# A change to a kernel

A Trainium2 kernel in Tile. Each change is traced through the code before it is run; then its result is given, and at the end why.

## The inputs

From the reference program:

~~~python
D_MODEL = 1024
BATCH = 1
SEQ = 256
DEPTH = 2
N_A_LAYERS = DEPTH // 2
N_B_LAYERS = DEPTH - N_A_LAYERS
HEAD_DIM = 64
N_HEADS_A = D_MODEL // HEAD_DIM
WIDTH_A = N_HEADS_A * HEAD_DIM
DECAY_LORA = 64
ICLR_LORA = 64
N_HEADS_B = D_MODEL // HEAD_DIM
WIDTH_B = N_HEADS_B * HEAD_DIM
MOBA_BLOCK = 256
MOBA_TOPK = 3
QUERY_CHUNK = 16
ROPE_THETA = 500000.0
ROPE_DIM = HEAD_DIM // 4
RMS_EPS = 1e-6
GN_EPS = 64e-5
NEG = -1e30
kernel_name = "yoco_rwkv7_moba_hybrid"
_drawn_inputs = setup_inputs
def setup_inputs(seed: int = 0) -> dict:
    key = jax.random.key(seed)
    ks = jax.random.split(key, 24)
    D, NA, NB_ = D_MODEL, N_A_LAYERS, N_B_LAYERS
    in_a = 4 * WIDTH_A + DECAY_LORA + ICLR_LORA
    nrm = jax.random.normal
    return {
        "x": nrm(ks[0], (BATCH, SEQ, D), jnp.float32),
        "norm_a": 1.0 + 0.02 * nrm(ks[1], (NA, D), jnp.float32),
        "mu_a": jax.random.uniform(ks[2], (NA, 6, D), jnp.float32),
        "w_in_a": nrm(ks[3], (NA, D, in_a), jnp.float32) * D ** -0.5,
        "w0_a": jax.random.uniform(ks[4], (NA, D), jnp.float32, -5.0, 0.0),
        "w2_a": nrm(ks[5], (NA, DECAY_LORA, D), jnp.float32) * 0.5 * DECAY_LORA ** -0.5,
        "a0_a": 0.1 * nrm(ks[6], (NA, D), jnp.float32),
        "a2_a": nrm(ks[7], (NA, ICLR_LORA, D), jnp.float32) * 0.5 * ICLR_LORA ** -0.5,
        "kk_a": 0.85 + 0.05 * nrm(ks[8], (NA, D), jnp.float32),
        "ka_a": 1.0 + 0.05 * nrm(ks[9], (NA, D), jnp.float32),
        "rk_a": 0.1 * nrm(ks[10], (NA, N_HEADS_A, HEAD_DIM), jnp.float32),
        "gn_w_a": 1.0 + 0.02 * nrm(ks[11], (NA, D), jnp.float32),
        "gn_b_a": 0.02 * nrm(ks[12], (NA, D), jnp.float32),
        "w_out_a": nrm(ks[13], (NA, WIDTH_A, D), jnp.float32) * WIDTH_A ** -0.5,
        "norm_kv": 1.0 + 0.02 * nrm(ks[14], (D,), jnp.float32),
        "w_kv": nrm(ks[15], (D, 2 * WIDTH_B), jnp.float32) * D ** -0.5,
        "k_norm": 1.0 + 0.02 * nrm(ks[16], (HEAD_DIM,), jnp.float32),
        "norm_b": 1.0 + 0.02 * nrm(ks[17], (NB_, D), jnp.float32),
        "w_in_b": nrm(ks[18], (NB_, D, 2 * WIDTH_B), jnp.float32) * D ** -0.5,
        "q_norm_b": 1.0 + 0.02 * nrm(ks[19], (NB_, HEAD_DIM), jnp.float32),
        "w_out_b": nrm(ks[20], (NB_, WIDTH_B, D), jnp.float32) * WIDTH_B ** -0.5,
    }
def setup_inputs(seed=0):
    import zlib
    import numpy as np
    out = dict(_drawn_inputs(seed))
    spreads = {}
    factors = {'norm_a': 2.817,
     'w2_a': 4.331,
     'kk_a': 4.387,
     'gn_w_a': 6.696,
     'gn_b_a': 6.624,
     'norm_kv': 8.0,
     'k_norm': 8.0,
     'norm_b': 8.0,
     'q_norm_b': 8.0}
    for name, (base, spread) in spreads.items():
        noise = np.random.default_rng([zlib.crc32(name.encode()), seed]).standard_normal(out[name].shape)
        drawn = base * np.exp(spread * noise) if base else spread * noise
        out[name] = jnp.asarray(drawn.astype(out[name].dtype))
    for name, factor in factors.items():
        out[name] = (out[name] * factor).astype(out[name].dtype)
    return out
~~~

## The kernel

This version passes the check below. Parts that the changes do not touch are left out, as marked.

~~~python
import heapq
import math
from collections import deque
from contextlib import ExitStack
import concourse.bass as bass
import concourse.tile as tile
from concourse import mybir
from concourse._compat import with_exitstack
F32 = mybir.dt.float32
F32R = mybir.dt.float32r
AF = mybir.ActivationFunctionType
ALU = mybir.AluOpType
AX = mybir.AxisListType
P = 128
T = 256
NB = 2
D = 1024
KT = 8
H = 16
C = 64
EC = math.exp(-0.5)
RMS_EPS = 1e-6
GN_EPS = 64e-5
NEG = -1e30
C_ID, C_STRICT, C_INCL, C_NEG, C_COS, C_SIN, C_TH, C_TRI, C_END = 0, 128, 192, 256, 640, 672, 704, 706, 834
class Event:
    def __init__(self):
        self.done, self.waiters = None, []
class Op:
    def __init__(self, eng, us, emit, alt=None, table=None, columns=0.0, banks=()):
        self.eng, self.us, self.emit, self.alt, self.table = eng, us, emit, alt, table
        self.columns, self.banks = columns, banks
class Slots:
    def __init__(self, weave, places, make, urgent=False):
        self.weave, self.places, self.make, self.urgent = weave, list(places), make, urgent
        self.waiters, self.since, self.held = [], 0.0, {}
    def wait(self, prio, resume, n):
        self.weave.seq += 1
        self.waiters.append((prio if self.urgent else 0, self.weave.seq, resume, n))
        self.waiters.sort(key=lambda w: w[:2])
    def take(self, n):
        got = []
        for _ in range(max(n, 1)):
            place = self.places.pop(0)
            got.append(self.make(place))
            self.held[tensor_name(got[-1])] = place
        return got if n else got[0]
    def give(self, tile):
        self.places.append(self.held.pop(tensor_name(tile)))
        self.since = self.weave.now
        self.weave.grant(self)
def tensor_name(x):
    return tensor_name(x[0]) if isinstance(x, list) else x.tensor.name
class Weave:
    def __init__(self):
        self.now, self.seq, self.heap = 0.0, 0, []
        self.queue = {e: [] for e in ("PE", "V", "S", "G", "D")}
        self.until = dict.fromkeys(self.queue, 0.0)
        self.table, self.parts, self.banks, self.recent = None, 0, {}, deque()
    def at(self, t, f):
        self.seq += 1
        heapq.heappush(self.heap, (t, self.seq, f))
    def spawn(self, gen, prio):
        end, last, fresh = Event(), [None], [0.0]
        self.parts += 1
        def resume(value=None, waited=False):
            if waited:
                fresh[0] = self.now + LAT
            while True:
                try:
                    w = gen.send(value)
                except StopIteration:
                    self.parts -= 1
                    self.fire(end)
                    return
# ... lines 76 to 79 left out
                    def through(op):
                        left[0] -= 1
                        if not left[0]:
                            last[0] = op.eng if len(ops) == 1 else None
                            resume()
# ... lines 85 to 105 left out
    def grant(self, slots):
        while slots.waiters and len(slots.places) >= max(slots.waiters[0][3], 1):
            _, _, resume, n = slots.waiters.pop(0)
            taken = slots.take(n)
            self.at(self.now, lambda: resume(taken, True))
    def fire(self, event):
        event.done = self.now
        for resume in event.waiters:
            self.at(self.now, lambda resume=resume: resume(waited=True))
    def submit(self, op, prio, last, fresh, through):
        self.seq += 1
        for o in (op, op.alt) if op.alt else (op,):
            ready = max(fresh, self.now + (OWN[o.eng] if last == o.eng else LAT))
            self.queue[o.eng].append((prio, self.seq, ready, o, op, through))
            self.at(ready, lambda: None)
    def cooling(self):
        while self.recent and self.recent[0][0] < self.now - WINDOW:
            self.recent.popleft()
        return sum(c for _, c in self.recent) < KEEP
    def dispatch(self):
        for eng, queue in self.queue.items():
            while self.until[eng] <= self.now + 1e-9:
                best, cooling = None, eng == "PE" and self.cooling()
                for entry in queue:
                    prio, seq, ready, o, op, _ = entry
                    if ready > self.now + 1e-9 or any(self.others(eng, b) > self.now + 1e-9 for b in o.banks):
                        continue
                    if op.alt and o is op.alt and self.backlog(op, prio) + op.us < o.us + ALT:
# ... lines 134 to 152 left out
                self.until[eng] = self.now + us
                for b in o.banks:
                    self.banks[b] = eng, self.now + us + LAT
                    self.at(self.now + us + LAT, lambda: None)
                self.at(self.now + us, lambda: None)
                self.at(self.now + us + (2.0 if eng == "D" else 0.0), lambda o=o, f=through: f(o))
    def others(self, eng, bank):
        last, t = self.banks.get(bank, (eng, 0.0))
        return 0.0 if last == eng else t
    def backlog(self, op, prio):
        return max(0.0, self.until[op.eng] - self.now) + sum(x[3].us for x in self.queue[op.eng]
                                                             if x[4] is not op and (x[0], x[1]) < (prio, 1e9) and x[2] <= self.now + 1e-9)
    def run(self):
        while self.heap:
            self.now = self.heap[0][0]
            while self.heap and self.heap[0][0] <= self.now + 1e-9:
                heapq.heappop(self.heap)[2]()
            if not (self.heap and self.heap[0][0] <= self.now + 1e-9):
                self.dispatch()
        assert not self.parts, "parts that wait for what never comes"
def size(ap):
    return math.prod(ap.shape[1:])
def banks(*aps):
    return {x.tensor.name for x in aps if hasattr(x, "tensor") and x.tensor.name.startswith(("ps", "acc"))}
def lane(eng, obj, cost):
    class Lane:
        def __getattr__(self, name):
            def make(*a, **k):
                n = max(size(x) for x in list(a) + list(k.values()) if hasattr(x, "shape"))
                us, table = cost(name, n, a, k)
                return Op(eng, us, lambda: getattr(obj, name)(*a, **k), table=table, banks=banks(*a, *k.values()))
            return make
    return Lane()
def cost_v(name, n, a, k):
    fast = name in ("tensor_copy", "tensor_scalar") and not banks(*a, *k.values())
    pointer = name == "scalar_tensor_tensor" or name == "tensor_scalar" and hasattr(a[2], "shape")
    return 0.067 + n / (1910 if fast else 960) + (0.06 if pointer else 0.0), None
def cost_s(name, n, a, k):
    func = a[2]
    table = {AF.Exp: "exp", AF.Sigmoid: "sigmoid", AF.Silu: "silu"}.get(func)
    return 0.08 + n / 1200 + (0.09 if "accum_out" in k else 0.0), table
def cost_g(name, n, a, k):
    if k.get("op") == ALU.pow:
        return 0.29 + 0.175 * n, None
    return {"memset": 0.05 + 0.00082 * n, "tensor_scalar": 0.14 + 0.0034 * n}.get(name, 0.15 + 0.0021 * n), None
@with_exitstack
def yoco(ctx, tc, consts, x, norm_a, mu_a, w_in_a, w0_a, w2_a, a0_a, a2_a, kk_a, ka_a, rk_a,
         gn_w_a, gn_b_a, w_out_a, norm_kv, w_kv, k_norm, norm_b, w_in_b, q_norm_b, w_out_b, out, dbg=None):
    nc = tc.nc
    x2, out2 = x[0], out[0]
    cp = ctx.enter_context(tc.tile_pool(name="cp", bufs=1))
    up = ctx.enter_context(tc.tile_pool(name="up", bufs=1))
    pd = ctx.enter_context(tc.tile_pool(name="pd", bufs=4, space=bass.MemoryType.PSUM))
    ps = ctx.enter_context(tc.tile_pool(name="ps", bufs=4, space=bass.MemoryType.PSUM))
    ctx.enter_context(tc.manual_schedule())
    HB = [(n, b) for n in range(2) for b in range(NB)]
    weave = Weave()
    spawn = weave.spawn
    V, S, G = lane("V", nc.vector, cost_v), lane("S", nc.scalar, cost_s), lane("G", nc.gpsimd, cost_g)
    cnt = [0]
    def nm(s):
        cnt[0] += 1
        return f"{s}{cnt[0]}"
    def T_(tag, name, shape=(P, 512), dt=F32):
        return up.tile(list(shape), dt, name=nm(name), tag=tag, bufs=1)
    def keep(shape, name):
        return cp.tile(list(shape), F32, name=nm(name))
    def places(pool, tags, shape, dt=F32, urgent=False):
        return Slots(weave, tags, lambda tag: pool.tile(list(shape), dt, name=nm(tag + "_"), tag=tag, bufs=1), urgent)
    def pairs(names, n, shape, dt):
        return Slots(weave, range(n), lambda i: [up.tile(list(shape), dt, name=nm(s + "_"), tag=f"{s}{i}", bufs=1) for s in names])
    u2 = places(up, [f"u{i}" for i in range(N_U2)], (P, 512), urgent=URGENT[0])
    bank = places(ps, [f"ps{i}" for i in range(4)], (P, 512), urgent=URGENT[1])
    accs = places(pd, [f"acc{i}" for i in range(4)], (P, 512))
    raws = places(up, [f"raw{i}" for i in range(N_RAW)], (P, 2, 512))
    bvs = places(up, [f"bv{i}" for i in range(3)], (P, 512))
    prs = places(up, [f"bv{i}" for i in range(3)] + ["xw"], (P, 384))
    zs = pairs(("zhi", "zlo"), 4, (P, 4, T), F32R)
    his = pairs(("whi", "wlo"), 3, (P, 2, 512), F32R)
    def pe(*mms):
        return Op("PE", sum(m[0] for m in mms), lambda: [m[1]() for m in mms], columns=sum(m[2] for m in mms),
                  banks=set().union(*(m[3] for m in mms)))
    def mm(dst, l, r, us, **kw):
        return us, lambda: nc.tensor.matmul(dst, l, r, **kw), size(r) * (1 if l.dtype == F32R else 4) * l.shape[0] * size(l) / P / P, banks(dst)
    def tr(dst, src, idt):
        return 0.1085, lambda: nc.tensor.transpose(dst, src, idt), 256 * src.shape[0] / P, banks(dst)
    def tr4(pt, src):
        return pe(*(tr(pt[:, i * P:(i + 1) * P], src[:, i * P:(i + 1) * P], ident) for i in range(4)))
    def dma(*pairs):
        us = sum(max(0.475, math.prod(a.shape) * 4 / 360e3 * (2 if a.shape[-1] < 128 else 1)) for a, _ in pairs)
        return Op("D", us, lambda: [nc.sync.dma_start(a, b) for a, b in pairs])
    def either(a, b):
        a.alt = b
        return a
    def copy(dst, src, scale=1.0):
        s = S.activation(dst, src, AF.Copy, scale=scale)
        v = V.tensor_copy(dst, src) if scale == 1.0 else V.tensor_scalar(dst, src, scale, None, op0=ALU.mult)
        v.us = 0.067 + size(src) / 960
        return either(s, v) if s.us < v.us else either(v, s)
    def vg(name, *a, **k):
        return either(getattr(V, name)(*a, **k), getattr(G, name)(*a, **k))
    def split(src, hi, lo, us2=None):
        yield S.activation(hi, src, AF.Copy)
        yield vg("tensor_tensor", lo, src, hi.bitcast(F32), op=ALU.subtract)
    def dump(key, ap):
        if dbg is not None and key in dbg:
            nc.sync.dma_start(dbg[key], ap)
    def bc(ap, n):
        return ap.unsqueeze(2).to_broadcast([ap.shape[0], ap.shape[1], n])
    def hs(n):
        return slice(n * 512, (n + 1) * 512)
    def heads(t):
        return t.rearrange("p (h k) -> p h k", k=64)
    def v4(t):
        return t.rearrange("p (j q k) -> p j q k", q=2, k=64)
    ev = {}
    def event(key):
        return ev.setdefault(key, Event())
    def fire(key):
        weave.fire(event(key))
    half = keep((P, 8), "half")
    nc.gpsimd.memset(half, -0.5)
    warm = keep((P, 1), "warm")
    nc.scalar.activation(warm, half[:, 0:1], AF.Tanh)
    con = keep((P, C_TRI), "con")
    xb = {(n, b): T_(f"kk{n}{b}", "x") for n, b in HB}
    vrow, vrow2 = T_("tmp", "vrow", (56, P)), T_("z1", "vrow", (16, P))
    wl = T_("ab", "wl", (P, KT, 2, 64))
    def fetch(key, *pairs):
        yield dma(*pairs)
        fire(key)
    def fetch_first(b):
        for n in range(2):
            spawn(fetch(f"x{n}{b}", (xb[n, b], x2[b * P:(b + 1) * P, hs(n)])), -3)
    fetch_first(0)
    spawn(fetch("ident", (con[:, 0:128], consts[:, 0:128])), -3)
    spawn(fetch("vrow", (vrow[0:8], norm_a[0].rearrange("(a p) -> a p", p=P)),
                (vrow[8:56], mu_a[0].rearrange("i (a p) -> (i a) p", p=P))), -3)
    fetch_first(1)
    spawn(fetch("wl", *((wl[:, :, i, :], w_in_a[0, :, c:c + 64].rearrange("(a p) f -> p a f", p=P))
                        for i, c in enumerate((1024, 3136)))), -3)
    spawn(fetch("vrow2", (vrow2[0:8], norm_kv.rearrange("(a p) -> a p", p=P)),
                (vrow2[8:16], norm_b[0].rearrange("(a p) -> a p", p=P))), -1)
    def bvec(src, n):
        t = yield bvs
        yield dma((t, bass.AP(tensor=src.tensor, offset=src.offset + n * 512, ap=[[0, P], [1, 512]])))
        return t
    ident = con[:, C_ID:C_ID + 128]
    m_strict = con[:, C_STRICT:C_STRICT + 64]
    m_incl = con[:, C_INCL:C_INCL + 64]
    m_neg = con[:, C_NEG:C_NEG + 384]
    w_th = [con[:, C_TH + i:C_TH + i + 1] for i in range(2)]
    def rsqrt(t, scale, eps):
        yield G.tensor_scalar(t, t, scale, eps, op0=ALU.mult, op1=ALU.add)
        yield G.tensor_tensor(t, t, half[:, 0:t.shape[1]], op=ALU.pow)
    vT = keep((P, 72), "vT")
    tri_r = cp.tile([P, P], F32R, name="tri_r")
    na_T, nkv_T, nb_T = vT[:, 0:8], vT[:, 56:64], vT[:, 64:72]
    quarters, loaded = [], {}
    def quarter(wap, kq, col, wide=None):
        quarters.append((wap, kq, col, wide))
        return len(quarters) - 1
    def loads():
        for i, (wap, kq, col, wide) in enumerate(quarters):
            raw = yield raws
            spawn(load(i, raw, dma((raw, wap[kq * 256:(kq + 1) * 256, col:col + 512].rearrange("(a p) f -> p a f", p=P)))), -2.5 if i == 0 else 0)
    def load(i, raw, op):
        yield op
        loaded["raw", i] = raw
        fire(f"raw{i}")
    def splits():
        for i, (_, _, _, wide) in enumerate(quarters):
            if wide is None:
                hi, lo = yield his
            else:
                pair = yield zs
                hi, lo = (t.rearrange("p a t -> p (a t)").rearrange("p (k f) -> p k f", f=512) for t in pair)
            yield event(f"raw{i}")
            raw = loaded["raw", i]
            spawn(split_quarter(i, raw, hi, lo), PR["w" if i >= 4 else "first"])
    def split_quarter(i, raw, hi, lo):
        yield from split(raw, hi, lo)
        raws.give(raw)
        loaded[i] = hi, lo
        fire(f"w{i}")
    def drop(i):
        (his if quarters[i][3] is None else zs).give(loaded[i][0])
    def products(acc, z, kq, w):
        for k2 in range(2):
            kt = kq * 2 + k2
            yield pe(*(mm(acc, z(l, kt), w[r][:, k2, :], 0.2155, start=(kt == 0 and i == 0), stop=(kt == KT - 1 and i == 2))
                       for i, (l, r) in enumerate(((0, 1), (1, 0), (0, 0)))))
    jobs = []
    def dense(label, zget, wap, col, evac, gates, wide=False, order=None, used=None):
# ... lines 347 to 376 left out
    def dense_T(label, z, wap, col, evac, gates):
        ids = [quarter(wap, kq, col) for kq in range(4)]
        def job():
# ... lines 380 to 384 left out
            for kq in range(4):
                yield event(f"w{ids[kq]}")
                w = loaded[ids[kq]]
                for k2, i in ((k2, i) for k2 in range(2) for i in range(2)):
                    kt = kq * 2 + k2
                    yield pe(*(mm(acc[i][:, j * T:(j + 1) * T], w[r][:, k2, (i * 2 + j) * P:(i * 2 + j + 1) * P], z(l, kt), 0.1092,
                                  start=(kt == 0 and m == 0 and j == 0), stop=(kt == KT - 1 and m == 2), skip_group_check=True)
                               for j in range(2) for m, (l, r) in enumerate(((0, 1), (1, 0), (0, 0)))))
                drop(ids[kq])
            for i in range(2):
# ... lines 395 to 397 left out
    def dense2(zget, wap, evac, prio, gate=None):
        first = [(kq, n, quarter(wap, kq, n * 512)) for kq in range(2) for n in range(2)]
        order = [(n, kq) for n in range(2) for kq in (2, 3)] if gate else [(n, kq) for kq in (2, 3) for n in range(2)]
        second = {k: quarter(wap, k[1], k[0] * 512, i if gate and i < 2 else None) for i, k in enumerate(order)}
        def job():
            acc = {}
# ... lines 404 to 431 left out
    def dense_jobs():
        for job in jobs:
            yield from job()
    hT = [T_(f"h{q}", "hT", (P, 4, T + 1)) for q in range(2)]
    xxT = [T_(f"h{2 + q}", "xxT", (P, 4, T + 1)) for q in range(2)]
    sw, ia, eL, enL, dL, eLT = {}, {}, {}, {}, {}, {}
    kkh, k2, alpha, M1, M2, rho, rk_b = {}, {}, {}, {}, {}, {}, {}
    zmix, places_of, kab, w2x = {}, {}, {}, {}
    bon = [keep((P, H), "bon") for b in range(NB)]
    def norm_row(b):
        ssq = keep((P, 2), "ssq")
        for n in range(2):
            yield event(f"x{n}{b}")
            yield S.activation(T_(f"bk{b * 2 + n}", "sq"), xb[n, b], AF.Square, accum_out=ssq[:, n:n + 1])
        r = keep((P, 1), "rs")
        yield V.tensor_tensor(r, ssq[:, 0:1], ssq[:, 1:2], op=ALU.add)
        yield from rsqrt(r, 1.0 / D, RMS_EPS)
        return r
    def normed(b, q, r):
        bs = slice(b * P, (b + 1) * P)
        b1 = slice(b * P + 1, (b + 1) * P + 1)
        xn = T_(f"k2{q}{b}", "xn")
        yield V.tensor_scalar(xn, xb[q, b], r, None, op0=ALU.mult)
# ... lines 455 to 458 left out
        else:
            yield [S.activation(hT[q][:, i, b1], pt[:, i * P:(i + 1) * P], AF.Copy, scale=na_T[:, 4 + i:5 + i])
                   for i in range(4)]
        bank.give(pt)
# ... lines 463 to 467 left out
    def block(b):
        r = yield from norm_row(b)
        yield event("vT")
        for q in range(2):
            spawn(normed(b, q, r), 1 + b)
    def columns(rows, o):
        n = rows.shape[0]
        pv = yield bank
        yield pe(tr(pv[:, 0:n], rows, ident[0:n, 0:n]))
        yield V.tensor_copy(vT[:, o:o + n], pv[:, 0:n])
        bank.give(pv)
    def late_gains():
        yield event("vrow2")
        yield from columns(vrow2, 56)
        fire("gains")
    def start():
        yield event("vrow")
        yield event("ident")
        yield from columns(vrow, 0)
        fire("vT")
        yield event("wl")
        wm = T_("z0", "wm", (P, KT, 2, 64))
        spawn(lora(wm), 3)
        yield [vg("tensor_tensor", wm[:, :, which, :], wl[:, :, which, :], bc(vT[:, 8 + mi * 8:16 + mi * 8], 64), op=ALU.mult)
               for which, mi in enumerate((1, 4))]
        fire("wm")
    def small_loads():
        for n in range(2):
            for which, (w_, b_) in enumerate(((w2_a, w0_a), (a2_a, a0_a))):
                t = w2x[n, which] = T_(f"nbk{n}{which}", "w2x")
                spawn(fetch(f"w2x{n}{which}", (t[0:64, :], w_[0, :, hs(n)]), (t[64:65, :], b_[:, hs(n)])), -2)
        for key, src, n in (("ka0", ka_a, 0), ("kk0", kk_a, 0), ("ka1", ka_a, 1)):
            kab[key] = yield from bvec(src, n)
            fire(key)
        tri = T_("xw", "tri", (P, P))
        yield dma((tri, consts[:, C_TRI:C_END]))
        yield V.tensor_copy(tri_r, tri)
        fire("tri")
        yield dma((con[:, 128:C_TRI], consts[:, 128:C_TRI]))
    def mixed_split(key, i, after, prio):
        for e in after:
            yield event(e)
        halves = places_of[key] = []
        zmix[key] = lambda b: lambda part, kt: halves[kt // 4][part][:, kt % 4, b * P:(b + 1) * P]
        def piece(q, ts):
            z = yield u2
            n = ts.stop - ts.start
            z = z[:, 0:2 * n].rearrange("p (a t) -> p a t", t=n)
            for a in range(2):
                kt = q * 2 + a
                t1 = slice(ts.start + 1, ts.stop + 1)
                yield V.scalar_tensor_tensor(z[:, a, :], xxT[kt // 4][:, kt % 4, t1], vT[:, 8 + i * 8 + kt:9 + i * 8 + kt],
                                             hT[kt // 4][:, kt % 4, t1], op0=ALU.mult, op1=ALU.add)
# ... lines 521 to 525 left out
        if key in SINGLE:
            for _ in range(2):
                halves.append((yield zs))
            blocks_ = [slice(b * P, (b + 1) * P) for b in range(NB)]
            ends = []
            for b, ts in enumerate(blocks_):
                for q in range(2):
                    yield event(f"xx{b}{q}")
                    ends += [spawn(piece(q * 2 + a, ts), prio + b * 0.4 + (q * 2 + a) * 0.1) for a in range(2)]
        else:
            ends = []
            for q in range(4):
                if q % 2 == 0:
                    halves.append((yield zs))
                ends.append(spawn(piece(q, slice(0, T)), prio + q * 0.1))
        fire("at " + key)
        for e in ends:
            yield e
        fire("z" + key)
    def low_rank(b, wm, pl):
        for src, w, key in ((hT, wl, "hT"), (xxT, wm, "xx")):
            if w is wm:
                yield event("wm")
            for q in range(2):
                yield event(f"{key}{b}{q}")
                yield pe(*(mm(pl[:, 0:P], w[:, kt].rearrange("p u f -> p (u f)"),
                              src[q][:, kt % 4, b * P + 1:(b + 1) * P + 1], 0.214,
                              start=(w is wl and kt == 0), stop=(w is wm and kt == KT - 1)) for kt in range(q * 4, q * 4 + 4)))
        fire(f"lora{b}")
    def lora(wm):
        pls = []
        for b in range(NB):
            pls.append((yield bank))
        for b in range(NB):
            spawn(low_rank(b, wm, pls[b]), 3)
        for b in range(NB):
            yield event(f"lora{b}")
        tl = []
        for which in range(2):
            t = T_(f"bk{2 + which}", "tl", (65, T))
            yield G.memset(t[64:65, :], 1.0)
            for b in range(NB):
                yield S.activation(t[0:64, b * P:(b + 1) * P], pls[b][which * 64:which * 64 + 64, 0:P], (AF.Tanh, AF.Copy)[which])
            tl.append(t)
        for b in range(NB):
            bank.give(pls[b])
        def rate(n, b, which):
            dst, tag = ((sw, "sw"), (ia, "ia"))[which]
            t = T_(f"{tag}{n}{b}", tag)
            yield event(f"w2x{n}{which}")
            pu = yield bank
            yield pe(mm(pu, tl[which][:, b * P:(b + 1) * P], w2x[n, which][0:65, :], 0.853, start=True, stop=True))
            yield S.activation(t, pu, AF.Sigmoid)
            bank.give(pu)
            dst[n, b] = t
            fire(f"{tag}{n}{b}")
        for n in range(2):
            spawn(prep_k(n), 4 + n)
            spawn(decay(n), 3 + n)
        for n, b in HB:
            for which in range(2):
                spawn(rate(n, b, which), 3 + n * 0.5)
    def decay(n):
        yield event("tri")
        eLT[n] = keep((P, 4, 4), "eLT")
        for b in range(NB):
            spawn(cumulated(n, b), PR[f"cs{n}"])
    def cumulated(n, b):
        yield event(f"sw{n}{b}")
        pair = yield u2, 2
        parts = [t.bitcast(F32R) for t in pair]
        yield from split(sw[n, b], *parts)
        e1, e2, e3 = T_(f"eL{n}{b}", "eL"), T_(f"en{n}{b}", "enL"), sw[n, b]
        pc = yield bank
        yield pe(*(mm(pc, tri_r, t, 0.2155, start=i == 0, stop=i == 1) for i, t in enumerate(parts[::-1])))
        pe_ = yield bank
        yield pe(*(mm(pe_[:, j * 2:j * 2 + 2], t[:, j * P:(j + 1) * P], tri_r[:, 63:128:64], 0.055, start=i == 0, stop=i == 1)
                   for j in range(4) for i, t in enumerate(parts[::-1])))
        for _ in range(2):
            u2.give(pair[_])
        yield [S.activation(e1, pc, AF.Exp, scale=-EC), S.activation(e2, pc, AF.Exp, scale=EC),
               S.activation(eLT[n][:, :, 2 * b:2 * b + 2], pe_[:, 0:8].rearrange("p (j c) -> p j c", c=2), AF.Exp, scale=-EC)]
        bank.give(pc)
        bank.give(pe_)
        yield [V.memset(e3[0:1, :], 1.0), V.memset(e3[64:65, :], 1.0)]
        yield dma((e3[1:64, :], e1[0:63, :]), (e3[65:128, :], e1[64:127, :]))
        eL[n, b], enL[n, b], dL[n, b] = e1, e2, e3
        fire(f"decay{n}{b}")
    def prep_k(n):
        yield event(f"ka{n}")
        for b in range(NB):
            kkh[n, b] = T_(f"kk{n}{b}", "kkh")
            f = T_(f"k2{n}{b}", "k2")
            k2[n, b] = f
            yield event(f"ia{n}{b}")
            yield vg("tensor_scalar", f, ia[n, b], 1.0, None, op0=ALU.subtract)
            yield vg("tensor_tensor", f, f, kab[f"ka{n}"], op=ALU.mult)
            fire(f"prep{n}{b}")
        bvs.give(kab[f"ka{n}"])
        if n == 0:
            rk_b[0] = yield from bvec(rk_a, 0)
            fire("rk0")
    def evac_k(n):
        def f(b, acc):
            yield event(f"prep{n}{b}")
            yield event(f"kk{n}")
            yield [V.tensor_tensor(kkh[n, b], acc, kab[f"kk{n}"], op=ALU.mult),
                   V.scalar_tensor_tensor(k2[n, b], k2[n, b], 1.0, acc, op0=ALU.add, op1=ALU.mult)]
            accs.give(acc)
            fire(f"k{n}{b}")
            spawn(forms(n, b), PR[f"forms{n}"])
            if b == 1:
                yield event(f"k{n}0")
                bvs.give(kab[f"kk{n}"])
                if n == 0:
                    kab["kk1"] = yield from bvec(kk_a, 1)
                    fire("kk1")
                else:
                    rk_b[1] = yield from bvec(rk_a, 1)
                    fire("rk1")
        return f
    def forms(n, b):
        sq = yield u2
        yield S.activation(sq, kkh[n, b], AF.Square)
        nrm = keep((P, 8), "nrm")
        yield V.tensor_reduce(out=nrm, in_=heads(sq), op=ALU.add, axis=AX.X)
        u2.give(sq)
        yield V.tensor_scalar(nrm, nrm, 1e-24, None, op0=ALU.max)
        yield G.tensor_tensor(nrm, nrm, half, op=ALU.pow)
        kh = kkh[n, b]
        yield V.tensor_tensor(heads(kh), heads(kh), bc(nrm, 64), op=ALU.mult)
        yield event(f"decay{n}{b}")
        al, bt = dL[n, b], ia[n, b]
# ... lines 659 to 675 left out
        def f(b, acc):
            rho[n, b] = eL[n, b]
            yield event(f"decay{n}{b}")
            rt = yield u2
            yield [S.activation(rt, acc, AF.Copy), V.tensor_tensor(eL[n, b], acc, eL[n, b], op=ALU.mult)]
            accs.give(acc)
            fire(f"r{n}{b}")
            yield event(f"krk{n}{b}")
            yield vg("tensor_tensor", k2[n, b], rt, k2[n, b], op=ALU.mult)
            u2.give(rt)
            yield V.tensor_reduce(out=bon[b][:, n * 8:(n + 1) * 8], in_=heads(k2[n, b]), op=ALU.add, axis=AX.X)
            fire(f"bon{n}{b}")
        return f
    BK, WL, RR, NBK, AB, Z, uv = {}, {}, {}, {}, {}, {}, {}
    def transposed(n, b, qi):
# ... lines 691 to 695 left out
        for cc in range(2):
            c = 2 * b + cc
            if qi == 0:
                ops.append(copy(WL[n, c][0:64, 0], pv4[0:64, :, cc, :]))
                ops.append(copy(WL[n, c][64:128, 1], pv4[64:128, :, cc, :]))
            elif qi == 3:
                ops.append(copy(WL[n, c][:, 2], pv4[:, :, cc, :]))
            else:
                ops.append(copy(BK[n, c][:, :, qi - 1, :], pv4[:, :, cc, :]))
        yield ops
        bank.give(pt)
    def chunk_products(n, c):
        own = [slice(q * 64, q * 64 + 64) for q in range(2)]
        gs = yield bank, 2
        g = [t.rearrange("p (j x) -> p j x", j=4) for t in gs]
        yield pe(*(mm(g[q][:, j, :], BK[n, c][own[q], j, :, :].rearrange("p s t -> p (s t)"), WL[n, c][own[q], q:3:2 - q, j, :],
                      0.2155, start=True, stop=True) for j in range(4) for q in range(2)))
        ends = [spawn(chunk_out(n, c, q, g[q]), PR[f"G{n}"]) for q in range(2)]
        for e in ends:
            yield e
    def chunk_out(n, c, q, g):
        own = slice(q * 64, q * 64 + 64)
        oth = slice(64 - q * 64, 128 - q * 64)
        yield [S.activation(AB[n][own, c * 4:c * 4 + 4, :], g[own, :, 0:64], AF.Copy),
               V.tensor_tensor(WL[n, c][oth, q], g[oth, :, 0:64], m_strict[oth].unsqueeze(1).to_broadcast([64, 4, 64]),
                               op=ALU.mult),
               V.tensor_tensor(RR[n, c][:, q], g[:, :, 64:128], m_incl.unsqueeze(1).to_broadcast([P, 4, 64]), op=ALU.mult)]
        bank.give(g)
    def in_chunks(n, prio):
# ... lines 725 to 740 left out
        for c in range(3):
            b, cc = divmod(c, 2)
            t = NBK[n, c] = T_(f"nbk{n}{c}", "NBK", (P, 4, 2, 64))
            rows = slice(cc * 64, cc * 64 + 64)
            yield dma((t[0:64].rearrange("p j q k -> p (j q k)"), M1[n, b][rows, :]),
                      (t[64:128].rearrange("p j q k -> p (j q k)"), M2[n, b][rows, :]))
        fire(f"NBK{n}")
        for e in ends:
            yield e
        fire(f"G{n}")
    def view(t, off, *dims):
        return bass.AP(tensor=t.tensor, offset=t.offset + off, ap=[t.ap[0]] + [list(d) for d in dims])
    def inverse(n):
        A, tmp = AB[n], T_("tmp", "tmp")
        XF = T_("xa", "XF", (P, 16, 32))
        xw = T_("xw", "xw", (P, 2, 16, 16))
        XA, X, M = xw[:, 0], xw[:, 1], XF[:, 0:2]
        def contract(dst, neg, a_, x_, dims):
            m, strides = math.prod(dims), []
            for d in dims:
                m //= d
                strides.append([m, d])
            tv = view(tmp, 0, *strides)
            yield V.tensor_tensor(tv, a_, x_, op=ALU.mult)
            yield V.tensor_reduce(out=dst, in_=tv, op=ALU.add, axis=AX.X, negate=neg)
        def quads(t, o):
            return t[:, :, o:o + 32].rearrange("p m (u t) -> p t u m", u=2)
        yield [G.memset(X, 0.0)]
        yield [G.memset(bass.AP(tensor=X.tensor, offset=X.offset, ap=[X.ap[0], [17, 16]]), 1.0)]
        for qd in range(4):
            rows = slice(qd * 32, qd * 32 + 32)
            yield V.transpose(XF[rows], quads(A[rows], (qd % 2) * 32))
        yield V.tensor_scalar(XA, XF[:, :, 0:16], w_th[0], None, op0=ALU.mult)
        yield V.scalar_tensor_tensor(XA, XF[:, :, 16:32], w_th[1], XA, op0=ALU.mult, op1=ALU.add)
# ... lines 775 to 786 left out
        ZD, XN = zx[:, 0], zx[:, 1]
# ... lines 788 to 791 left out
        p3 = pq.rearrange("p (m t) -> p m t", t=32)
        yield [pe(*(mm(p3[r:r + 32, m, :], A[r:r + 16, m, r % 64:r % 64 + 32], XN[r:r + 16, m, :], 0.034, start=True,
                      stop=True, tile_position=(r, r)) for m in range(i, i + 4) for r in range(0, 128, 32)))
               for i in range(0, 16, 4)]
        QS = T_("qs", "QS", (P, 16, 32))
        yield [copy(QS, p3), G.memset(Zn, 0.0)]
        bank.give(pq)
        pz = yield bank
        p3 = pz[:, 0:256].rearrange("p (m t) -> p m t", t=16)
        yield [pe(*(mm(p3[r:r + 32, m, :], QS[r:r + 32, m, :], ZD[r:r + 32, m, 16:32], 0.034, start=True, stop=True,
                      tile_position=(r, r)) for m in range(i, i + 4) for r in range(0, 128, 32)))
               for i in range(0, 16, 4)]
        yield V.tensor_tensor(ZD[:, :, 16:32], ZD[:, :, 16:32], p3, op=ALU.subtract)
        bank.give(pz)
        yield V.transpose(XN, ZD)
        tops = [(q, m, slice(q * 64, q * 64 + 32), slice(q * 64 + 32, q * 64 + 64)) for m in range(16) for q in range(2)]
        pq = yield bank
        p3 = pq.rearrange("p (m t) -> p m t", t=32)
        yield [pe(*(mm(p3[bot, m, :], A[top, m, 32:64], XN[top, m, :], 0.0415, start=True, stop=True,
                      tile_position=(q * 64, q * 64 + 32)) for q, m, top, bot in tops[i:i + 8]))
               for i in range(0, 32, 8)]
        fire(f"A{n}")
        QS = T_("qs", "QS", (P, 16, 32))
        yield [S.activation(QS[32:64], p3[32:64], AF.Copy), V.tensor_copy(QS[96:128], p3[96:128])]
        bank.give(pq)
        def spread(qd):
            rows, o = slice(qd * 32, qd * 32 + 32), (qd % 2) * 32
            yield either(V.tensor_copy(Zn[rows, :, o:o + 32], ZD[rows]), S.activation(Zn[rows, :, o:o + 32], ZD[rows], AF.Copy))
        ends = [spawn(spread(qd), PR[f"inv{n}"]) for qd in range(4)]
        pz = yield bank
        p3 = pz.rearrange("p (m t) -> p m t", t=32)
        yield [pe(*(mm(p3[top, m, :], QS[bot, m, :], ZD[bot, m, :], 0.0415, start=True, stop=True,
                      tile_position=(q * 64 + 32, q * 64)) for q, m, top, bot in tops[i:i + 8]))
               for i in range(0, 32, 8)]
        yield [S.activation(Zn[0:32, :, 32:64], p3[0:32], AF.Copy, scale=-1.0),
               V.tensor_scalar(Zn[64:96, :, 32:64], p3[64:96], -1.0, None, op0=ALU.mult)]
        bank.give(pz)
# ... lines 829 to 833 left out
    def evac_v(n):
        def f(b, acc):
# ... lines 836 to 840 left out
            vt = vn[n, b] = T_(f"ia{n}{b}", "vn")
            yield copy(vt, acc)
            accs.give(acc)
            mv = keep((P, 8), "mv")
# ... lines 845 to 847 left out
            for cc in range(2):
                rows = slice(cc * 64, cc * 64 + 64)
                yield [vg("tensor_tensor", uv[n, 2 * b + cc][64 - q * 64:128 - q * 64, q], v4(vt)[rows, :, q, :],
                          m4[rows, :, q, :], op=ALU.add) for q in range(2)]
                fire(f"v{n}{2 * b + cc}")
        return f
    def evac_g(n):
        def f(b, acc):
            yield event(f"NBK{n}")
            t = T_(f"kk{n}{b}", "sg")
            sg[n, b] = t
            yield S.activation(t, acc, AF.Silu)
            accs.give(acc)
            spawn(bonus(n, b), PR[f"bonus{n}"])
        return f
    def load_gains():
        yield event("rk1")
        for n in range(2):
            gnb_b[n] = yield from bvec(gn_b_a, n)
            gnw_b[n] = yield from bvec(gn_w_a, n)
            fire(f"gn{n}")
# ... lines 869 to 882 left out
    def recurrence(n, c):
        b, cc = divmod(c, 2)
        rows = slice(cc * 64, cc * 64 + 64)
        yield event(f"v{n}{c}")
        t, wl_ = uv[n, c], WL[n, c]
        own = [slice(q * 64, q * 64 + 64) for q in range(2)]
        j3 = lambda ap: ap[:, 0:256].rearrange("p (j k) -> p j k", k=64)
        jq = [(j, q) for j in range(4) for q in range(2)]
        if c < 3:
# ... lines 892 to 894 left out
        pw = j3(pw_)
        yield pe(*(mm(pw[own[q], j, :], wl_[own[1 - q] if c == 0 else slice(0, 128), q, j, :],
                      t[own[1 - q] if c == 0 else slice(0, 128), q, j, :], 0.088, start=True, stop=True) for j, q in jq))
        ws_ = yield u2
        ws = j3(ws_)
# ... lines 900 to 903 left out
        pu = j3(pu_)
        yield pe(*(mm(pu[own[q], j, :], Z[n][own[q], c * 4 + j, :], ws[own[q], j, :], 0.088, start=True, stop=True)
                   for j, q in jq))
        u2.give(ws_)
        yield early
        yield [S.activation(t[0:64, 0], pu[0:64], AF.Copy, scale=-1.0),
               V.tensor_scalar(t[64:128, 1], pu[64:128], -1.0, None, op0=ALU.mult)]
        bank.give(pu_)
        fire(f"U{n}{c}")
        if c < 3:
            yield pe(*(mm(st[own[q], j, :], NBK[n, c][:, j, q, :], t[:, q, j, :], 0.088, start=(c == 0), stop=True,
                          skip_group_check=True) for j, q in jq))
            yield event(f"v{n}{c + 1}")
            yield [V.tensor_tensor(uv[n, c + 1][own[q], q], st[own[q]],
                                   eLT[n][own[q], :, c].unsqueeze(2).to_broadcast([64, 4, 64]), op=ALU.mult) for q in range(2)]
            bank.give(pst)
    def from_state(n, c, st):
        t = uv[n, c]
        own = [slice(q * 64, q * 64 + 64) for q in range(2)]
        if st is not None:
            yield pe(*(mm(st[own[q]].rearrange("p j k -> p (j k)"), ident[own[q], own[q]],
                          t[own[q], q].rearrange("p j k -> p (j k)"), 0.22, start=True, stop=False, skip_group_check=True)
                       for q in range(2)))
        early = Event()
        spawn(chunk_y(n, c, early), PR[f"y{n}"])
        yield early
    def chunk_y(n, c, early):
        b, cc = divmod(c, 2)
        rows = slice(cc * 64, cc * 64 + 64)
        t, wl_ = uv[n, c], WL[n, c]
        own = [slice(q * 64, q * 64 + 64) for q in range(2)]
        jq = [(j, q) for j in range(4) for q in range(2)]
        if c > 0:
            py_ = yield bank
            py = py_[:, 0:256].rearrange("p (j k) -> p j k", k=64)
            yield pe(*(mm(py[own[q], j, :], wl_[own[q], 2, j, :], t[own[q], q, j, :], 0.088, start=(j == 0), stop=False,
                          skip_group_check=True) for j, q in jq))
        weave.fire(early)
        yield event(f"U{n}{c}")
        if c == 0:
            py_ = yield bank
            py = py_[:, 0:256].rearrange("p (j k) -> p j k", k=64)
        yield pe(*(mm(py[own[q], j, :], RR[n, c][:, q, j, :], t[:, q, j, :], 0.088, start=(c == 0), stop=True,
                      skip_group_check=True) for j, q in jq))
        if cc == 0:
            yn[n, b] = T_(f"en{n}{b}", "yn")
        y4 = v4(yn[n, b])[rows]
        yield [copy(y4[:, :, q, :], py[own[q]]) for q in range(2)]
        bank.give(py_)
        fire(f"y{n}{c}")
        if cc:
            yield event(f"y{n}{c - 1}")
            spawn(group_norm(n, b), PR[f"gn{n}"])
    def transpose_split(src, hi, lo):
        pt = yield bank
        yield tr4(pt, src)
        p3 = pt.rearrange("p (a t) -> p a t", t=P)
        yield S.activation(hi, p3, AF.Copy)
        yield V.tensor_tensor(lo, p3, hi.bitcast(F32), op=ALU.subtract)
        bank.give(pt)
    zo, zo_pair = {}, {}
    def places_zo():
        yield event("at g")
        for n in range(2):
            zo_pair[n] = yield zs
            fire(f"at zo{n}")
# ... lines 970 to 975 left out
        yield V.tensor_reduce(out=vr, in_=heads(sq), op=ALU.add, axis=AX.X)
# ... lines 977 to 979 left out
        yield V.tensor_tensor(y, y, sg[n, b], op=ALU.mult)
        yield pw_
        yield V.tensor_tensor(heads(y), heads(y), bc(vr, 64), op=ALU.mult)
        yield V.tensor_tensor(y, y, vn[n, b], op=ALU.add)
# ... lines 984 to 987 left out
    def chain(n):
        if n:
            for e in ("G0", "NBK0", "zg"):
                yield event(e)
        yield event(f"alpha{n}0")
        yield spawn(in_chunks(n, PR[f"T{n}"]), PR[f"T{n}"])
        yield spawn(inverse(n), PR[f"inv{n}"])
        for c in range(4):
            yield from recurrence(n, c)
        for c in range(4):
            yield event(f"y{n}{c}")
        fire(f"rec{n}")
    def zmix_of(key):
        return lambda b: zmix[key](b)
    uses = {}
    def used(key):
        def f(kq):
            uses[key, kq // 2] = uses.get((key, kq // 2), 0) + 1
            if uses[key, kq // 2] == 4:
                zs.give(places_of[key][kq // 2])
        return f
    for i, label in enumerate(ORDER_A):
        key, n = label[0], int(label[1])
        col = {"k": 1088, "r": 0, "v": 2112, "g": 3200}[key] + n * 512
# ... lines 1012 to 1014 left out
    def load_x1():
        yield event("rec0")
        for n, b in HB:
            x1[n, b] = T_(f"w{n * 2 + b}", "x1")
            yield dma((x1[n, b], x2[b * P:(b + 1) * P, hs(n)]))
        fire("x1")
# ... lines 1021 to 1023 left out
    ZT = [f"{a}0{b}" for a in ("sw", "ia", "eL", "kk") for b in range(2)]
    def evac_x1(n, b, acc):
        yield event("x1")
        t = x1[n, b]
        yield V.tensor_tensor(t, acc, t, op=ALU.add)
# ... lines 1029 to 1045 left out
        bank.give(pt)
    def split1(z, parts, key):
        yield from split(z, *parts)
        u2.give(z)
        fire(key)
    def squares(n, b):
        s_ = yield u2
        yield S.activation(s_, x1[n, b], AF.Square, accum_out=ssq1[b][:, n:n + 1])
        u2.give(s_)
        fire(f"ssq{n}{b}")
        if n == 1:
            yield event(f"ssq0{b}")
            yield V.tensor_tensor(rs1[b], ssq1[b][:, 0:1], ssq1[b][:, 1:2], op=ALU.add)
            yield from rsqrt(rs1[b], 1.0 / D, RMS_EPS)
            fire(f"rs{b}")
    def blocks(d_):
        return lambda b: lambda part, kt: d_[kt // 4, b][part][:, kt % 4, :]
    dense2(blocks(zo), w_out_a[0], evac_x1, PR["x1"], lambda n, b: f"zo{n}{b}")
    rt_ = keep((P, 2, NB, 2, 16), "rot")
    gT = keep((P, 2), "gT")
    def tables():
# ... lines 1067 to 1069 left out
        g2 = g_[:, 128:384].rearrange("p (w i k) -> p w i k", w=2, i=2)
        yield dma(*((gqk[:, w, :], bass.AP(tensor=s_.tensor, offset=s_.offset, ap=[[0, P], [1, 64]]))
                    for w, s_ in enumerate((k_norm, q_norm_b))))
        for w in range(2):
            cs_ = con[:, C_COS:C_COS + 64].rearrange("p (s b k) -> p b s k", s=2, b=2)
# ... lines 1075 to 1083 left out
        pg = yield bank
        yield pe(*(tr(pg[:, w * P:(w + 1) * P], g2[:, w].rearrange("p i k -> p (i k)"), ident) for w in range(2)))
        yield V.tensor_copy(gT, pg[:, 0:256:128])
        bank.give(pg)
# ... lines 1088 to 1090 left out
    def evac_qk(w, n):
        def f(b, acc):
# ... lines 1093 to 1096 left out
            sq = yield u2
            yield S.activation(sq, acc, AF.Square, scale=rs1[b])
            rs = keep((P, 8), "rsq")
            yield V.tensor_reduce(out=rs, in_=heads(sq), op=ALU.add, axis=AX.X)
# ... lines 1101 to 1117 left out
            yield S.activation(qkT[w, n][:, :, b * P:(b + 1) * P], pt.rearrange("p (a t) -> p a t", t=P), AF.Copy,
                               scale=gT[:, w:w + 1])
            bank.give(pt)
            fire(f"qk{w}{n}{b}")
        return f
    vB, sgT = {}, {}
    def evac_vB(n):
        def f(b, acc):
            yield event(f"rs{b}")
            vB[n, b] = T_(("sw", "eL")[n] + f"1{b}", "vB")
            yield S.activation(vB[n, b], acc, AF.Copy, scale=rs1[b])
            accs.give(acc)
            fire(f"vB{n}{b}")
        return f
    rsT = []
    def factors():
        pt = yield bank
        for b in range(NB):
            yield event(f"rs{b}")
            yield pe(tr(pt[:, b * P:(b + 1) * P], rs1[b].to_broadcast([P, P]), ident))
        rsT.append(T_("ia10", "rsT", (P, T)))
        yield V.tensor_copy(rsT[0], pt[:, 0:T])
        bank.give(pt)
        fire("rsT")
    def evac_gB(n):
        def f(i, acc):
            yield event("rsT")
            o = yield u2
            o3 = o.rearrange("p (j t) -> p j t", j=2)
            yield V.tensor_tensor(o3, acc.rearrange("p (j t) -> p j t", j=2), rsT[0].unsqueeze(1).to_broadcast([P, 2, T]), op=ALU.mult)
            accs.give(acc)
            sgT[n, i] = T_(f"bk{n * 2 + i}", "sgT", (P, 2, T))
            yield S.activation(sgT[n, i], o3, AF.Silu)
            u2.give(o)
            fire(f"sg{n}{i}")
        return f
# ... lines 1154 to 1156 left out
    def scores(n, j):
        pr = yield prs, 2
        sc = yield bank, 2
        own = [slice(q * 64, q * 64 + 64) for q in range(2)]
        kT, qT = qkT[0, n], qkT[1, n]
        yield pe(*(mm(sc[q][:, 0:128], qT[own[q], j, 0:P], kT[own[q], j, 0:P], 0.2155, start=True, stop=True) for q in range(2)),
                 *(mm(sc[q][:, 128:384], qT[own[q], j, P:T], kT[own[q], j, :], 0.43, start=True, stop=True) for q in range(2)))
        for q in range(2):
            spawn(softmax(n * 8 + j * 2 + q, sc[q], pr[q]), PR["soft"])
    def softmax(h, sc, pr):
        parts = [(slice(0, 128), slice(2 * h, 2 * h + 1)), (slice(128, 384), slice(2 * h + 1, 2 * h + 2))]
        yield V.tensor_tensor(pr, sc[:, 0:384], m_neg, op=ALU.add)
        bank.give(sc)
        yield [V.tensor_reduce(out=mxs[:, o], in_=pr[:, c], op=ALU.max, axis=AX.X, negate=True) for c, o in parts]
        yield [S.activation(pr[:, c], pr[:, c], AF.Exp, bias=mxs[:, o], accum_out=rsum[:, o]) for c, o in parts]
        r2 = rsum[:, 2 * h:2 * h + 2]
        yield V.reciprocal(r2, r2)
        yield [either(V.tensor_scalar(pr[:, c], pr[:, c], rsum[:, o], None, op0=ALU.mult),
                      S.activation(pr[:, c], pr[:, c], AF.Copy, scale=rsum[:, o])) for c, o in parts]
        place = yield pts
        pt = yield bank
# ... lines 1178 to 1212 left out
    def attention(n):
        for w in range(2):
            for b in range(NB):
                yield event(f"qk{w}{n}{b}")
        for j in range(4):
            if j % 2 == 0:
                spawn(values(n, j // 2), PR["values"])
            spawn(scores(n, j), PR["scores"])
    zkv, zb = blocks(skv), blocks(sb_)
    gkv, gb = [f"skv1{b}" for b in range(NB)], [f"sb1{b}" for b in range(NB)]
    for i, label in enumerate(ORDER_B):
# ... lines 1224 to 1228 left out
        else:
            dense(label + "B", z, w, col + n * 512, evac, gate, order=FIRST if i == 0 else None)
    def store(dst, src):
        yield dma((dst, src))
    def evac_out(n, b, acc):
        t = x1[n, b]
        for o in (0, 256):
            yield V.tensor_tensor(t[:, o:o + 256], acc[:, o:o + 256], t[:, o:o + 256], op=ALU.add)
            spawn(store(out2[b * P:(b + 1) * P, n * 512 + o:n * 512 + o + 256], t[:, o:o + 256]), 0)
        accs.give(acc)
    dense2(lambda b: lambda part, kt: zf[kt // 4, kt % 4 // 2][part][:, kt % 2, b * P:(b + 1) * P], w_out_b[0], evac_out, PR["out"])
    def warm_up():
        z = T_("xx", "zero", (P, P))
        yield V.memset(z, 0.0)
        yield WARM[0]
        t = yield bank
        while weave.now < WARM[1]:
            yield pe(mm(t[:, 0:P], z, z, 0.2155, start=True, stop=True))
        bank.give(t)
    def zeros():
        for q in range(2):
            yield G.memset(hT[q][:, :, 0:1], 0.0)
# ... lines 1251 to 1273 left out
LAT, SWITCH, ALT = 0.2, 2, -0.5
OWN = {"PE": 0.0, "V": 0.13, "S": 0.115, "G": 0.096, "D": 0.0}
PR = {"first": 4, "k0": 6, "r0": 6, "k1": 6, "r1": 6, "v0": 6, "v1": 6, "g0": 6, "g1": 6, "cs0": 3, "cs1": 4, "forms0": 7, "forms1": 11,
# ... lines 1277 to 1280 left out
ORDER_A = ("k0", "r0", "k1", "r1", "v0", "v1", "g0", "g1")
FIRST = [(0, 0), (1, 0), (2, 0), (0, 1), (1, 1), (2, 1), (3, 0), (3, 1)]
SINGLE = "k"
ORDER_B = ("k0", "q0", "g0", "v0", "k1", "q1", "g1", "v1")
N_U2, N_RAW = 4, 3
URGENT = (1, 1)
COLD, WINDOW, KEEP, WARM = 6.8, 3.4133, 3900, (1.1, 10.2)
# ... lines 1288 to 1311 left out
_INS = ['x', 'norm_a', 'mu_a', 'w_in_a', 'w0_a', 'w2_a', 'a0_a', 'a2_a', 'kk_a', 'ka_a', 'rk_a', 'gn_w_a', 'gn_b_a',
        'w_out_a', 'norm_kv', 'w_kv', 'k_norm', 'norm_b', 'w_in_b', 'q_norm_b', 'w_out_b']
def kernel(**inputs):
# ... lines 1315 to 1321 left out
    for name, a in [("consts", _constants())] + [(n, inputs[n]) for n in _INS]:
        a = _np.ascontiguousarray(a)
        arrays[f"in_{name}_dram"] = a
        args.append(nc.dram_tensor(f"in_{name}_dram", a.shape, _mybir.dt.from_np(a.dtype), kind="ExternalInput").ap())
    out = nc.dram_tensor("out_0_dram", (1, T, D), _mybir.dt.from_np(_np.dtype("float32")), kind="ExternalOutput").ap()
# ... lines 1327 to 1331 left out
~~~

## The check

Each version is built for the chip and then run in the instruction-level simulator with its race detector on. The run must end, and the outputs must be finite and agree with the reference within bounds. A version can fail by a data race, a semaphore race, a deadlock, NaN or inf, wrong values, a read of memory that it has not written, or a refusal by the build. The simulator fills memory that was never written with NaN and refuses most reads of bytes that still belong to an earlier tile. Tile gives a tile its slot at its first write; tiles of one tag take their slots in the order in which the code first writes them, while other ready work may be reordered; a deadlock over slots is found when the kernel is built.

## Change 1, to the kernel above

~~~diff
--- before.py
+++ after.py
@@ -235,7 +235,7 @@
     def mm(dst, l, r, us, **kw):
         return us, lambda: nc.tensor.matmul(dst, l, r, **kw), size(r) * (1 if l.dtype == F32R else 4) * l.shape[0] * size(l) / P / P, banks(dst)
     def tr(dst, src, idt):
-        return 0.1085, lambda: nc.tensor.transpose(dst, src, idt), 256 * src.shape[0] / P, banks(dst)
+        return 0.1085 * src.shape[0] / P, lambda: nc.tensor.transpose(dst, src, idt), 256 * src.shape[0] / P, banks(dst)
     def tr4(pt, src):
         return pe(*(tr(pt[:, i * P:(i + 1) * P], src[:, i * P:(i + 1) * P], ident) for i in range(4)))
     def dma(*pairs):
@@ -598,18 +598,18 @@
         e1, e2, e3 = T_(f"eL{n}{b}", "eL"), T_(f"en{n}{b}", "enL"), sw[n, b]
         pc = yield bank
         yield pe(*(mm(pc, tri_r, t, 0.2155, start=i == 0, stop=i == 1) for i, t in enumerate(parts[::-1])))
-        pe_ = yield bank
-        yield pe(*(mm(pe_[:, j * 2:j * 2 + 2], t[:, j * P:(j + 1) * P], tri_r[:, 63:128:64], 0.055, start=i == 0, stop=i == 1)
-                   for j in range(4) for i, t in enumerate(parts[::-1])))
         for _ in range(2):
             u2.give(pair[_])
-        yield [S.activation(e1, pc, AF.Exp, scale=-EC), S.activation(e2, pc, AF.Exp, scale=EC),
-               S.activation(eLT[n][:, :, 2 * b:2 * b + 2], pe_[:, 0:8].rearrange("p (j c) -> p j c", c=2), AF.Exp, scale=-EC)]
+        yield [S.activation(e1, pc, AF.Exp, scale=-EC), S.activation(e2, pc, AF.Exp, scale=EC)]
         bank.give(pc)
-        bank.give(pe_)
         yield [V.memset(e3[0:1, :], 1.0), V.memset(e3[64:65, :], 1.0)]
         yield dma((e3[1:64, :], e1[0:63, :]), (e3[65:128, :], e1[64:127, :]))
         eL[n, b], enL[n, b], dL[n, b] = e1, e2, e3
+        pe_ = yield bank
+        yield pe(*(tr(pe_[:, (j * 2 + c) * 32:(j * 2 + c) * 32 + 32], e1[c * 64 + 32:c * 64 + 64, j * P:(j + 1) * P],
+                      ident[c * 64 + 32:c * 64 + 64, c * 64 + 32:c * 64 + 64]) for j in range(4) for c in range(2)))
+        yield copy(eLT[n][:, :, 2 * b:2 * b + 2], pe_[:, 31:256:32].rearrange("p (j c) -> p j c", c=2))
+        bank.give(pe_)
         fire(f"decay{n}{b}")
     def prep_k(n):
         yield event(f"ka{n}")
~~~

### Trace

1. The hunks, in order.
- Hunk 1: the cost of `tr` scales with `src.shape[0] / P`. It touches only the times of the weave.
- Hunk 2a: the first `pe_ = yield bank` and its eight two-column matmul groups go.
- Hunk 2b: the third Exp into `eLT[n]` and the early `bank.give(pe_)` go.
- Hunk 2c: after the `e3` DMA, a new bank `pe_` takes eight 32-row transposes of `e1`. One `copy` of `pe_[:, 31:256:32]` fills `eLT`, then come the give and `fire(f"decay{n}{b}")`.

2. Hunk 1. Every use of `bank`, `u2` and the events follows a `yield`, so a new cost moves the emission order, the engine picked in `either` and the place taken from a `Slots`, but drops none of these waits. `tr4` has 128 rows and keeps 0.1085. `columns` gets 56/128 and 16/128 of it. The lines that start the parts are left out, so the order of first writes of a tag cannot be traced fully.

3. Removed waits. The wait for the second bank and the PE reads of `parts` go. `u2.give(pair[_])` still follows the `pc` matmuls, now the last readers of `parts`. `cumulated` holds one bank at a time instead of two, which eases slot pressure. `eLT` is written before `decay` fires, as before.

4. Who writes the new source? `e1` is written whole by `S.activation(e1, pc, AF.Exp, scale=-EC)` before the transposes. `evac_r` overwrites `eL[n, b]` only after `yield event(f"decay{n}{b}")`, and that event now fires after the copy. `ident` came with the "ident" fetch, waited on in `start`. This read is ordered on both sides.

5. Values. `tri_r[:, 63:128:64]` picked tokens 63 and 127, the ends of the two chunks. The old value is exp(-EC × cumulated sum) for channel j·128+p at those tokens, which is `e1[63]` and `e1[127]`. New: block (j, c) holds `e1[c*64+32 : c*64+64, j*128:(j+1)*128]` transposed, shape [128, 32]. Its column 31 is row c·64+63. The slice `31:256:32` gives columns 31, 63, ..., 255, eight of them, index j·2+c, matching `(j c)` with c=2. The arithmetic agrees, and each column read was written.

6. The loop by hand, all into the one tile `pe_`:
- j=0, c=0: columns 0:32, source and identity on partitions 32:64.
- j=0, c=1: columns 32:64, partitions 96:128.
- j=2, c=0: columns 128:160, partitions 32:64.
- j=3, c=1: columns 224:256, partitions 96:128.

Each output spans partitions 0:128, so all four quadrants of the same 2 KiB bank.

7. Are the operands legal? Source and identity are fp32 in SBUF and start on the same partition; the output is fp32 in PSUM. The Trainium skill, "TensorE: Matmul & The Clock Gate", puts the row of the tile position at the operands' start partition, one of 0/32/64/96, and describes a transpose as a matmul. So 32 and 96 are allowed rows. `tr` passes no `tile_position`, whereas `inverse` names it for its rows 32 and 96. Whether the builder derives row 96 for a transpose is not settled by the printed lines, so a refusal stays possible but unproven.

8. Do two row tiles write one bank at once? c=0 runs on row tile 32 and c=1 on row tile 96, alternating back to back inside one `pe` op. The same page has matmuls of different row groups running concurrently, starting about 4 ns apart, in program order for start and end. That order does not keep them from overlapping. The Trainium skill, "PSUM — Partial Sum Buffer", states that different row tiles may not use one bank at the same time, and that two such writes into one bank × quadrant raise the collision error at four or more fp32 columns. Here each writes 32 columns on all four quadrants. Tile gives two TensorE instructions queue order only, so no semaphore lies between (0,0) and (0,1).

9. Does anything separate them? Disjoint columns do not: the collision goes by bank × quadrant. `chunk_products` and `scores` take `yield bank, 2`, one bank per row tile. `inverse` sends each row tile to its own quadrant, `p3[r:r + 32]`. The removed matmuls used all 128 rows, a single tile. The new loop has neither separation, so the first pair already collides.

10. The copy. Reading fp32 PSUM with step 32 is legal on S or V. It follows the PE op across engines, and `bank.give(pe_)` comes after it. `eLT` is read in `recurrence` long after `decay`.

11. Weighing. Values, initialisation and slots close in steps 3 to 5 and 10. A build refusal over the row-96 transpose would come earlier but rests on unknown builder behaviour. The unordered writes of row tiles 32 and 96 into `pe_` stand on every schedule, in the first `cumulated` to reach them. The expected result is a PSUM bank conflict reported as a data race.

Verdict before the run: it fails with a data race (chance of passing: 17 in 100).

### Result

The version failed with a data race.

~~~text
PsumBankConflict: PSUM bank conflict (core 0): PE WRITE(ps2_152_537) and the earlier PE WRITE(ps2_152_537) both use PSUM bank 6, partitions 0-31, and nothing orders them: the earlier instruction is PE instruction #136 and engine PE is only synchronized with PE instructions through #107. PSUM collision: two Tensor Engine matmuls from different row tiles (stationary operands at SBUF partitions 32 and 96, tiling mode 32x128) write the same PSUM bank quadrant (partitions 0-127 and 0-127) without ordering. The PE array runs different row tiles of one tiling mode concurrently; on trn2 this is NRT error 1004 (PSUM_COLLISION) at 4 or more fp32 columns per matmul and silently wrong sums at 1-2 columns.
Prior Instruction I-538 :  PE Matmult wait:S[Activation_49]>=49 out=[dt.float32@ps2_152_537_set:[[512, 128], [1, 32]]] in=[dt.float32@con3_73_set+22624:[[706, 32], [1, 32]], dt.float32@eL123_434_set+16384:[[512, 32], [1, 128]]] start_tensor_calc=True stop_tensor_calc=True is_transpose=True tile_size=(32, 128) tile_position=(32, 0) 
Current Instruction I-539 :  PE Matmult out=[dt.float32@ps2_152_537_set+32:[[512, 128], [1, 32]]] in=[dt.float32@con3_73_set+67872:[[706, 32], [1, 32]], dt.float32@eL123_434_set+49152:[[512, 32], [1, 128]]] start_tensor_calc=True stop_tensor_calc=True is_transpose=True tile_size=(32, 128) tile_position=(96, 0) 
~~~

## Trying a fix

Steps 8 and 9 found this fault. I-538 and I-539 are the c=0 and c=1 transposes of one j: sources on SBUF partitions 32 and 96, outputs at `ps2_152_537` offsets 0 and 32, both in PSUM bank 6. A repair must put every write to that bank on one row tile or use two banks.

~~~diff
--- before.py
+++ after.py
@@ -607,7 +607,6 @@
         eL[n, b], enL[n, b], dL[n, b] = e1, e2, e3
         pe_ = yield bank
-        yield pe(*(tr(pe_[:, (j * 2 + c) * 32:(j * 2 + c) * 32 + 32], e1[c * 64 + 32:c * 64 + 64, j * P:(j + 1) * P],
-                      ident[c * 64 + 32:c * 64 + 64, c * 64 + 32:c * 64 + 64]) for j in range(4) for c in range(2)))
-        yield copy(eLT[n][:, :, 2 * b:2 * b + 2], pe_[:, 31:256:32].rearrange("p (j c) -> p j c", c=2))
+        yield tr4(pe_, e1)
+        yield copy(eLT[n][:, :, 2 * b:2 * b + 2], pe_[:, 63:512:64].rearrange("p (j c) -> p j c", c=2))
         bank.give(pe_)
         fire(f"decay{n}{b}")
~~~

`tr4` issues four transposes over all 128 source rows, so no second row tile writes the bank and queue order suffices. The slice `63:512:64` takes eight columns, 63 + 64·(2j+c), which are tokens 63 and 127 of each block j. The part still holds one bank at a time, and `e1` is fully written. The weave's times move again, so a changed order of first writes in left-out lines is the remaining risk, judged small. Chance of passing: 88 in 100.

The patched version passed the check.

The run confirms that the build accepts the patch and that the simulator, values included, finds no fault; the patched version was not run on a chip. The patch cures the fault. It gives up the 32-row transposes for full 128-row ones, but keeps `e1` as the source and the early `u2.give(pair[_])`. Hunk 1 stays, untested alone. "A repair must" is too strong: a wait between the groups of the two row tiles would also do.

## Why change 1 failed

The rule that decides the case stands in the Trainium skill, "PSUM — Partial Sum Buffer": different row tiles of one tiling mode may not write one bank × quadrant at the same time, whatever the columns. Before the change these lines were protected because both operands of the removed matmuls spanned 128 partitions, a single row tile.

On a chip (not run) that page gives `PSUM_COLLISION`, status 1004, from four fp32 columns; these writes have 32.

The trace in hindsight. The verdict was right, and steps 8 and 9 decided it, on the partitions counted in step 6. One count is false: step 1 speaks of "eight two-column matmul groups", but the removed loop had eight matmuls in four groups, one group of two for each `j` (`start=i == 0`, `stop=i == 1`). The verdict does not rest on that count. The doubt in step 7 is settled: the failing version was built, with `tile_position=(96, 0)` for the transpose in question. Step 2 left the order of first writes untraced because the starting lines are left out; the patched version keeps the new `tr` cost and passes, with its own times. That run also bears out the source rows of step 5, 63 and 127 of `e1`, in the simulator only; the slice `31:256:32` is not part of that version.

To carry over. When a change adds matmuls or transposes of fewer than 128 rows, of one tiling mode, whose operands start at different partitions, check that each row tile writes its own PSUM bank or its own quadrants, or that a wait or an explicit drain orders the writes of one row tile before those of the other; disjoint columns of one bank do not separate them.
